# A change to a kernel

A Trainium2 kernel in raw Bass. Each change is traced through the code before it is run; then its result is given, and at the end why.

## The inputs

From the reference program:

~~~python
D_MODEL = 1024
BATCH = 1
SEQ = 256
DEPTH = 2
N_A_LAYERS = DEPTH // 2
N_B_LAYERS = DEPTH - N_A_LAYERS
DIFF_HEADS = 8
DIFF_SUB_DIM = D_MODEL // (2 * DIFF_HEADS)
DIFF_V_DIM = 2 * DIFF_SUB_DIM
SWA_Q_HEADS = 16
SWA_KV_HEADS = 2
SWA_HEAD_DIM = D_MODEL // SWA_Q_HEADS
SWA_GROUP = SWA_Q_HEADS // SWA_KV_HEADS
SWA_KV_WIDTH = SWA_KV_HEADS * SWA_HEAD_DIM
WINDOW = 128
BLOCK = 128
D_FF = 2816
ROPE_THETA = 500000.0
ROT_DIM = SWA_HEAD_DIM // 4
NORM_EPS = 1e-5
kernel_name = "yoco_diffattn_swa_sink_macaron"
_drawn_inputs = setup_inputs
def setup_inputs(seed: int = 0) -> dict:
    key = jax.random.key(seed)
    ks = iter(jax.random.split(key, 40))
    f32 = jnp.float32
    def dense(shape, fan_in):
        return jax.random.normal(next(ks), shape, f32) * (fan_in ** -0.5)
    def gain(shape):
        return 1.0 + 0.02 * jax.random.normal(next(ks), shape, f32)
    def small(shape, s):
        return s * jax.random.normal(next(ks), shape, f32)
    x = jax.random.normal(next(ks), (BATCH, SEQ, D_MODEL), f32)
    offsets = jax.random.randint(next(ks), (BATCH, 1), 0, 4096, dtype=jnp.int32)
    positions = jnp.arange(SEQ, dtype=jnp.int32)[None, :] + offsets
    return {
        "x": x,
        "positions": positions,
        "ln_ffn1": gain((DEPTH, D_MODEL)),
        "ffn1_w_gate": dense((DEPTH, D_MODEL, D_FF), D_MODEL),
        "ffn1_w_up": dense((DEPTH, D_MODEL, D_FF), D_MODEL),
        "ffn1_w_down": dense((DEPTH, D_FF, D_MODEL), D_FF),
        "ln_mix": gain((DEPTH, D_MODEL)),
        "ln_ffn2": gain((DEPTH, D_MODEL)),
        "ffn2_w_gate": dense((DEPTH, D_MODEL, D_FF), D_MODEL),
        "ffn2_w_up": dense((DEPTH, D_MODEL, D_FF), D_MODEL),
        "ffn2_w_down": dense((DEPTH, D_FF, D_MODEL), D_FF),
        "a_w_qkv": dense((N_A_LAYERS, D_MODEL, 3 * D_MODEL), D_MODEL),
        "a_w_o": dense((N_A_LAYERS, D_MODEL, D_MODEL), D_MODEL),
        "a_lambda_q1": small((N_A_LAYERS, DIFF_SUB_DIM), 0.1),
        "a_lambda_k1": small((N_A_LAYERS, DIFF_SUB_DIM), 0.1),
        "a_lambda_q2": small((N_A_LAYERS, DIFF_SUB_DIM), 0.1),
        "a_lambda_k2": small((N_A_LAYERS, DIFF_SUB_DIM), 0.1),
        "a_subln": gain((N_A_LAYERS, DIFF_V_DIM)),
        "b_w_q": dense((N_B_LAYERS, D_MODEL, D_MODEL), D_MODEL),
        "b_b_q": small((N_B_LAYERS, D_MODEL), 0.02),
        "b_sinks": small((N_B_LAYERS, SWA_Q_HEADS), 0.5),
        "b_w_o": dense((N_B_LAYERS, D_MODEL, D_MODEL), D_MODEL),
        "b_b_o": small((N_B_LAYERS, D_MODEL), 0.02),
        "kv_norm": gain((D_MODEL,)),
        "kv_w_k": dense((D_MODEL, SWA_KV_WIDTH), D_MODEL),
        "kv_b_k": small((SWA_KV_WIDTH,), 0.02),
        "kv_w_v": dense((D_MODEL, SWA_KV_WIDTH), D_MODEL),
        "kv_b_v": small((SWA_KV_WIDTH,), 0.02),
        "final_norm": gain((D_MODEL,)),
    }
def setup_inputs(seed=0):
    import zlib
    import numpy as np
    out = dict(_drawn_inputs(seed))
    spreads = {}
    factors = {'ln_ffn1': 4.238,
     'ln_ffn2': 6.343,
     'a_subln': 4.293,
     'b_b_q': 8.0,
     'b_sinks': 28.689,
     'b_b_o': 31.84,
     'kv_norm': 8.0,
     'kv_b_k': 59.708,
     'kv_b_v': 35.688,
     'final_norm': 7.506}
    for name, (base, spread) in spreads.items():
        noise = np.random.default_rng([zlib.crc32(name.encode()), seed]).standard_normal(out[name].shape)
        drawn = base * np.exp(spread * noise) if base else spread * noise
        out[name] = __import__('jax').numpy.asarray(drawn.astype(out[name].dtype))
    for name, factor in factors.items():
        out[name] = (out[name] * factor).astype(out[name].dtype)
    return out
~~~

## The kernel

This version passes the check below. Parts that the changes do not touch are left out, as marked.

~~~python
import math
from contextlib import ExitStack
import numpy as np
import concourse.bass as bass
from concourse import mybir
F32 = mybir.dt.float32
F32R = mybir.dt.float32r
BF16 = mybir.dt.bfloat16
I32 = mybir.dt.int32
ALU = mybir.AluOpType
ACT = mybir.ActivationFunctionType
AX = mybir.AxisListType
P = 128
D = 1024
SEQ = 256
FF = 2816
KT = D // P
NPOS = SEQ // P
BANK = 512
UNIT = 2048
UNITS_HELD = 4
CH = 256
N_CHUNK = FF // CH
FT = FF // P
GU_UNITS = 2 * N_CHUNK
DN_UNITS = FT // 2
FFN_UNITS = GU_UNITS + DN_UNITS
H_BLOCKS = N_CHUNK // 2
H_READS = 4
HEADS = 8
HD = 64
ROT = 16
KVW = 128
# ... lines 34 to 36 left out
SCALE = HD ** -0.5
MASKED = -3.0e38
U_FFN1_0 = 0
U_QKV = U_FFN1_0 + FFN_UNITS
U_WO_A = U_QKV + 12
U_FFN2_0 = U_WO_A + 4
U_KV = U_FFN2_0 + FFN_UNITS
U_FFN1_1 = U_KV + 1
U_WQ = U_FFN1_1 + FFN_UNITS
# ... lines 46 to 51 stand in the diff
    def __init__(self):
        self.n = {}
        self.turn = None
        self.per_turn = {}
    def next(self, key):
        self.n[key] = self.n.get(key, 0) + 1
        return self.last(key)
    def last(self, key):
        n = self.n.get(key, 0)
        if self.turn is not None and key in self.per_turn:
            return self.turn * self.per_turn[key] + n
        return n
    def enter(self, turn, per_turn):
        self.turn, self.per_turn, self.before = turn, per_turn, dict(self.n)
    def leave(self, turns):
        for key in set(self.n) | set(self.per_turn):
# ... lines 68 to 70 left out
        self.turn = None
# ... lines 72 to 75 left out
        part = math.floor(rest / 2.0 ** e) * 2.0 ** e
# ... lines 77 to 79 left out
def trunk(nc, a, out):
    with ExitStack() as ctx:
        def sb(name, shape, dt=F32):
            return ctx.enter_context(nc.sbuf_tensor(name, shape, dt))
        def sem(name):
            return ctx.enter_context(nc.semaphore(name))
        raw = sb("raw", [P, UNITS_HELD, UNIT])
# ... lines 87 to 92 stand in the diff
        hT_hi = sb("hT_hi", [P, FT, SEQ], F32R)
        with nc.sbuf_tensor("att_2", [P, FT * SEQ], F32) as att_2:
            pass
        hT_lo = sb("hT_lo", [P, FT, SEQ], F32R)
# ... lines 97 to 103 stand in the diff
        bkv = sb("bkv", [P, 2 * KVW])
        gsub = sb("gsub", [P, KVW])
        gains = sb("gains", [P, 6 * KT])
# ... lines 107 to 131 left out
        rden = sb("rden", [P, NPOS, HEADS, 2])
        sink_e = sb("sink_e", [P, NPOS, HEADS, 2])
        coef = sb("coef", [P, NPOS, HEADS])
# ... lines 135 to 152 stand in the diff
        x_turned = [[silu[:, pos, :, :].rearrange("p j n -> p (j n)"), h[:, pos, :]] for pos in range(NPOS)]
        x_bounce = nc.dram_tensor("x_bounce", (NPOS, 2, P, BANK), F32).ap()
        x_landed = [[xn[:, pos, BANK * j:BANK * (j + 1)] for j in range(2)] for pos in range(NPOS)]
        k_turned = [[xn[:, pos, BANK * j:BANK * (j + 1)] for j in range(2)] for pos in range(NPOS)]
        k_bounce = nc.dram_tensor("k_bounce", (NPOS, 2, P, BANK), F32).ap()
        last_turned = [h[:, pos, CH:2 * CH] for pos in range(NPOS)]
        last_bounce = nc.dram_tensor("h_last_bounce", (NPOS, P, CH), F32).ap()
        last_landed = [xn[:, pos, BANK:BANK + CH] for pos in range(NPOS)]
        qT = att_2[:, 2 * D:4 * D].rearrange("p (k s) -> p k s", k=HEADS)
        k_wide = [f[:, 4 * D:5 * D] for f in (att_1, att_2)]
# ... lines 163 to 166 left out
        bank = [ctx.enter_context(nc.psum_tensor(f"bank{b}", [P, BANK], F32)) for b in range(8)]
# ... lines 168 to 170 left out
        s_raw = [sem(f"s_raw{i}") for i in range(UNITS_HELD)]
# ... lines 172 to 177 left out
        s_vec = [sem(f"s_vec{i}") for i in range(VEC_RING)]
        s_hi = sem("s_hi")
        s_lo = sem("s_lo")
        s_used = sem("s_used")
        s_filled = sem("s_filled")
        s_read = [sem(f"s_read{b}") for b in range(8)]
# ... lines 184 to 188 left out
        s_lamd = sem("s_lamd")
# ... lines 190 to 209 left out
        s_y_hi = sem("s_y_hi")
        s_y_lo = [sem(f"s_y_lo{i}") for i in range(NPOS)]
        s_hipart = sem("s_hipart")
# ... lines 213 to 218 stand in the diff
        s_dve = sem("s_dve")
        s_pool = sem("s_pool")
        s_rope = sem("s_rope")
# ... lines 222 to 237 left out
        def acc(pos, j):
            return 2 * pos + j
        def slot(u):
            return u % UNITS_HELD
        def own(pos):
            return slice(P * pos, P * (pos + 1))
# ... lines 244 to 309 left out
        def o_bank(layer, pos, j):
            return (((acc(0, 0), acc(1, 1)), (4, 6)), ((acc(0, 0), acc(1, 1)), (acc(1, 0), 6)))[layer][pos][j]
        def o_count(layer, pos, j):
            return 2 * NPOS * layer + half_no(pos, j)
        def kv_bank(pos):
            return (acc(0, 1), 6)[pos]
        def silu_of(pos, j, g):
# ... lines 317 to 322 stand in the diff
            n = VECS.index(name)
            return n % VEC_RING, 16 * (n // VEC_RING + 1)
        filled = {}
        FILLED_PER_TURN = 2
        taken = {}
        def in_sbuf(eng, key):
            b, n = taken[key]
            eng.wait_ge(s_read[b], n)
# ... lines 331 to 340 left out
        def _(pe):
            uses = [0] * 8
            count = [0]
            def take(b, turn=None):
                if turn is not None:
                    pe.wait_ge(s_read[b], turn + uses[b])
                elif uses[b]:
                    pe.wait_ge(s_read[b], uses[b])
                uses[b] += 1
# ... lines 350 to 353 left out
            def note(key, b):
                taken[key] = b, uses[b]
            def unit_ready(u, turn=None):
                pe.wait_ge(s_lo, u + 1 if turn is None else turn * UNITS_HELD + (u + 1))
            def columns_pass(u, half, pos, j, key, turn=None, part=None, name=None):
# ... lines 359 to 371 left out
                for k, i in terms:
# ... lines 373 to 377 left out
                    cols = slice(BANK * k, BANK * (k + 1))
                    xs, ws = ((xT_hi, w_hi), (xT_hi, w_lo), (xT_lo, w_hi))[i]
# ... lines 380 to 383 left out
                if pos == 1:
                    mm.then_inc(s_used, 1)
                elif half == 1:
                    fill(mm, key)
                if half == 1:
                    note((*key, pos), b)
            def last_rows_pass(u, kt0, key):
                for j in range(2):
                    for k in range(2):
                        kt = kt0 + k
                        cols = slice(D * k + BANK * j, D * k + BANK * (j + 1))
                        for i, (lhs, ws) in enumerate(((hT_hi, w_hi), (hT_hi, w_lo), (hT_lo, w_hi))):
                            mm = nc.tensor.matmul(bank[acc(1, j)][:, :], lhs[:, kt, own(1)], ws[:, slot(u), cols],
                                                  start=False, stop=(k == 1 and i == 2))
                    if j == 0:
# ... lines 399 to 410 stand in the diff
                    kt = kt0 + k
                    for j in range(2):
# ... lines 413 to 419 stand in the diff
                        cols = slice(D * k + BANK * j, D * k + BANK * (j + 1))
                        mm = nc.tensor.matmul(bank[acc(pos, j)][:, :], lhs_lo[:, kt, own(pos)],
                                              w_hi[:, slot(u), cols], start=False, stop=(kt == n_kt - 1))
                if part == 0:
                    return
                if pos == 1:
                    mm.then_inc(s_used, 1)
                elif kt == n_kt - 1:
                    fill(mm, key)
# ... lines 429 to 434 stand in the diff
                    mm = nc.tensor.transpose(bank[b][:, P * i:P * (i + 1)], src, ident[:, :])
                fill(mm, key)
                note(key, b)
            def tiles(view, j):
                return [view[:, BANK * j + P * i:BANK * j + P * (i + 1)] for i in range(4)]
            def x_transposes(*key):
                for j, b in enumerate(x_banks(0)):
                    in_sbuf(pe, (*key, 0, j))
# ... lines 443 to 450 left out
            def ffn(f, u0, name, next_name):
# ... lines 452 to 454 left out
                def first_tile(kt, pos):
# ... lines 456 to 459 left out
                    if k == 0:
                        pe.wait_ge(s_first_lo, first_halves().index((pos, u)) + 1)
# ... lines 462 to 518 left out
                def down(ts, pos):
                    for i in ts:
                        if (pos, i) == (1, 2 * H_BLOCKS - 2):
# ... lines 522 to 534 stand in the diff
                    if f == 0:
                        pe.wait_ge(s_gain_rows, 16 * len(RAW))
                        take(6)
                        fill(nc.tensor.transpose(bank[6][:, 0:6 * KT], gain_rows, ident[0:6 * KT, 0:6 * KT]), ("gains",))
                        note(("gains",), 6)
                    if next_name not in FIRST_MOVES:
                        x_transposes("down", f)
                    down((8, 9, 10), 1)
                else:
                    down((8, 9), 1)
                    pe.wait_ge(s_last_lo[1], f + 1)
                    last_rows_pass(u0 + FFN_UNITS - 1, FT - 2, ("down", f))
            def kv_pass(pos):
# ... lines 548 to 554 left out
                for kt in range(KT):
                    cols = slice(w * kt, w * (kt + 1))
# ... lines 557 to 559 left out
                if pos == 0:
                    mm.then_inc(s_used, 1)
# ... lines 562 to 707 left out
            fill(nc.tensor.transpose(bank[2][:, 0:KT], first_rows, ident[0:KT, 0:KT]), ("first",))
# ... lines 709 to 782 left out
        def _(sp):
            def load(u, parts, turn=None):
                if u >= UNITS_HELD:
                    n = u - UNITS_HELD + 1
                    sp.wait_ge(s_lo, n if turn is None else turn * UNITS_HELD + n)
                for i, (dst, src) in enumerate(parts):
                    sp.dma_start(dst, src).then_inc(s_raw[slot(u)], 16)
# ... lines 790 to 801 left out
            def h_last_in(f, pos):
                sp.wait_ge(s_last_bounced[pos], (f + 1) * 16)
                src = last_bounce[pos].rearrange("(a i) (q n) -> q i a n", a=4, q=H_READS)
                for q in range(H_READS):
                    dst = last_landed[pos][32 * q:32 * (q + 1), :].rearrange("p (a n) -> p a n", a=4)
                    sp.dma_start(dst, src[q]).then_inc(s_last_hT[pos], 16)
            def x_moved(name, pos):
# ... lines 809 to 815 left out
                for j in range(2):
                    if name == "kv_norm":
                        out(j)
                    sp.wait_ge(s_x_bounced[pos][j], 16 * (m + 1))
                    src = x_bounce[pos, j].rearrange("(a i) (q n) -> q i a n", a=4, q=H_READS)
                    for q in range(H_READS):
                        dst = x_landed[pos][j][32 * q:32 * (q + 1), :].rearrange("p (a n) -> p a n", a=4)
                        sp.dma_start(dst, src[q]).then_inc(s_x_landed[pos][j], 16)
            def ffn(f, u0, name, w_gate, w_up, w_down, l, *vectors):
                gate = w_gate[l].rearrange("(k p) f -> p k f", p=P)
                up = w_up[l].rearrange("(k p) f -> p k f", p=P)
                def unit(u, half, col, turn=None):
                    dst = raw[:, slot(u), :].rearrange("p (k g c) -> p k g c", k=4, g=2)
                    load(u, [(dst[:, :, i, :], w[:, 4 * half:4 * half + 4, bass.ds(col, CH)])
                             for i, w in enumerate((gate, up))], turn)
                for i, (kt0, kt1) in enumerate(FIRST_PARTS) if f == 0 else ():
                    dst = raw[:, kt0 // 4, BANK * (kt0 % 4):BANK * (kt0 % 4 + kt1 - kt0)].rearrange(
                        "p (k g c) -> p k g c", k=kt1 - kt0, g=2)
                    for g, w in enumerate((gate, up)):
                        if g == 0 or i >= 2:
                            sp.dma_start(dst[:, :, g, :], w[:, kt0:kt1, 0:CH]).then_inc(first_full(i), 16)
# ... lines 837 to 846 left out
                        x_moved(name, 1)
                def down(*ts):
                    view = w_down[l].rearrange("(k p) n -> p k n", p=P)
# ... lines 850 to 856 stand in the diff
                    h_in(f, 0, 0)
                    unit(u0 + 9, 1, 4 * CH)
# ... lines 859 to 861 left out
                    unit(u0 + 11, 1, 5 * CH)
                with sp.Fori(1 if f == 0 else 0, LOOP_TURNS) as turn:
# ... lines 864 to 869 stand in the diff
                    h_out(f, 1, turn)
                    h_in(f, 1, turn)
# ... lines 872 to 880 stand in the diff
                h_out(f, 0, 4)
                down(2, 3)
                h_in(f, 0, 4)
                down(4, 5)
                h_out(f, 1, 4)
                h_in(f, 1, 4)
                for pos in range(NPOS):
                    h_last_out(f, pos)
# ... lines 889 to 895 stand in the diff
                    dst = raw[:, slot(u0 + i), :].rearrange("p (k n) -> p k n", k=2)
                    load(u0 + i, [(dst[:, k, :], view[:, 2 * i + k, :]) for k in range(2)])
            def k_exchanged(pos):
                for j in range(2):
                    sp.wait_ge(s_k_turned, half_no(pos, j))
                    sp.dma_start(k_bounce[pos, j], k_turned[pos][j]).then_inc(s_k_bounced[j], 16)
                for j in range(2):
                    sp.wait_ge(s_k_bounced[j], 16 * (pos + 1))
                    src = k_bounce[pos, j].rearrange("(a i) (q n) -> q i a n", a=4, q=H_READS)
                    own_part = k_wide[j][:, BANK * pos:BANK * (pos + 1)]
                    for q in range(H_READS):
                        dst = own_part[32 * q:32 * (q + 1), :].rearrange("p (a n) -> p a n", a=4)
                        sp.dma_start(dst, src[q]).then_inc(s_k_landed[pos], 16)
            def columns(u0, n_chunks, w, name):
                view = w.rearrange("(k p) n -> p k n", p=P)
                for c in range(n_chunks):
                    for half in range(2):
                        u = u0 + 2 * c + half
                        dst = raw[:, slot(u), :].rearrange("p (k n) -> p k n", k=4)
                        load(u, [(dst[:, 2 * i:2 * i + 2, :],
                                  view[:, 4 * half + 2 * i:4 * half + 2 * i + 2, BANK * c:BANK * (c + 1)])
                                 for i in range(2)])
# ... lines 918 to 928 stand in the diff
                sp.dma_start(x[:, pos, cols], a["x"][0, own(pos), cols]).then_inc(s_x[2 * pos + j], 16)
            load_x(0, 0)
# ... lines 931 to 936 left out
            dst = raw[:, slot(U_KV), :].rearrange("p (k g c) -> p k g c", k=KT, g=2)
            load(U_KV, [(dst[:, :, i, :], a[w].rearrange("(k p) n -> p k n", p=P))
# ... lines 939 to 943 left out
            sp.wait_ge(s_xn, 1)
            sp.dma_start(out[0, own(0), :], xn[:, 0, :]).then_inc(s_out, 16)
            sp.wait_ge(s_xn, 2)
            sp.dma_start(out[0, own(1), BANK:D], xn[:, 1, BANK:D]).then_inc(s_out, 16)
            sp.wait_ge(s_out, 16 * 3)
        @block.gpsimd
        def _(pool):
            t = Tally()
            def link(ins):
                ins.then_inc(s_pool, 1)
                pool.wait_ge(s_pool, t.next("pool"))
# ... lines 955 to 959 left out
            def norm_scale(pos):
                pool.wait_ge(s_ss, t.next("ss"))
# ... lines 962 to 1068 left out
            for pos in range(NPOS):
# ... lines 1070 to 1072 left out
                for e in range(2):
                    ins = nc.gpsimd.tensor_copy(kdup[:, pos, :, e, :], keys)
                ins.then_inc(s_kdup, 1)
            norm_scale(0)
            norm_scale(1)
            for pos in range(NPOS):
                for j in range(2):
                    in_sbuf(pool, ("q_b", j, pos))
                    cols = slice(BANK * j, BANK * (j + 1))
                    rope(xn[:, pos, cols].rearrange("p (g d) -> p g d", d=HD), HEADS, pos).then_inc(s_rope, 1)
# ... lines 1083 to 1089 left out
        def _(act):
            act.dma_start(first_rows, a["ln_ffn1"][0, :].rearrange("(k p) -> k p", p=P)).then_inc(s_first_rows, 16)
            first_up = a["ffn1_w_up"][0].rearrange("(k p) f -> p k f", p=P)
            for kt in range(2):
                act.dma_start(tile_of(raw, kt)[:, CH:2 * CH], first_up[:, kt, 0:CH]).then_inc(first_full(kt), 16)
            def split(u, turn=None):
                if u >= N_UNITS:
                    return
                grow = 0 if turn is None else turn
                act.wait_ge(s_raw[slot(u)], grow * 32 + 32 * (u // UNITS_HELD + 1))
                if u >= UNITS_HELD:
# ... lines 1101 to 1106 stand in the diff
                    if t.last(key):
                        act.wait_ge(done, t.last(key))
            def square(pos, key=None):
                if key is None:
                    for j in range(2):
                        act.wait_ge(s_x[2 * pos + j], 16)
                else:
                    in_sbuf(act, (*key, pos, 1))
# ... lines 1115 to 1118 left out
            def x_hi(name, key=None):
                for j in range(2):
# ... lines 1121 to 1124 left out
                    nc.scalar.activation(x_parts(name)[0][:, 4 * j:4 * j + 4, own(0)],
                                         y_of(name, j).rearrange("p (t s) -> p t s", t=4),
                                         ACT.Copy).then_inc(s_y_hi, 1)
            def landed_hi(name, pos, j):
                act.wait_ge(s_x_landed[pos][j], 16 * H_READS * (move_no(name, pos) + 1))
                for kt in range(4 * j, 4 * j + 4):
                    nc.scalar.activation(squares(x_parts(name)[0], pos, kt), landed_tile(pos, kt), ACT.Copy,
                                         scale=gain_column(name, kt)).then_inc(s_land_hi[pos], 1)
            def ffn(f, u0, name, aside=None):
                def silu_gate(pos, j, g, turn=None):
                    if pos == 0:
                        n = filled["gu", f, g, j]
                        act.wait_ge(s_filled, n if turn is None else turn * FILLED_PER_TURN + n)
                    else:
                        n = u0 + 4 * g + 2 * j + 2
                        act.wait_ge(s_used, n if turn is None else turn * UNITS_HELD + n)
                    nc.scalar.activation(silu_of(pos, j, g), bank[acc(pos, j)][:, 0:CH], ACT.Silu,
                                         scale=rstd[:, pos:pos + 1]).then_inc(s_silu, 1)
                def h_hi(pos, g, turn=0):
                    act.wait_ge(s_hT[pos], (block_no(f, g) + turn) * 16 * H_READS)
                    nc.scalar.activation(hT_hi[:, bass.ds((g + turn) * 4, 4), own(pos)].rearrange("p t (q s) -> p t q s", q=4),
                                         landed[pos].rearrange("p (q t s) -> p t q s", q=4, t=4),
                                         ACT.Copy).then_inc(s_hipart, 1)
                def h_last_hi(pos):
                    act.wait_ge(s_last_hT[pos], (f + 1) * 16 * H_READS)
                    nc.scalar.activation(hT_hi[:, FT - 2:FT, own(pos)].rearrange("p t (q s) -> p t q s", q=4),
                                         last_landed[pos].rearrange("p (q t s) -> p t q s", q=4, t=2),
                                         ACT.Copy).then_inc(s_hipart, 1)
                def turn_of(g, turn=None):
                    if g == 0:
# ... lines 1155 to 1157 left out
                                landed_hi("kv_norm", 1, j)
                        else:
                            landed_hi(name, 1, 0)
                            landed_hi(name, 1, 1)
                    silu_gate(0, 1, g, turn)
                    split(u0 + 4 * g + 4, turn)
                    split(u0 + 4 * g + 5, turn)
                    if g:
                        h_hi(1, g - 1, 0 if turn is None else turn)
# ... lines 1167 to 1172 stand in the diff
                    h_hi(0, g, 0 if turn is None else turn)
                    silu_gate(0, 0, g + 1, turn)
                def first_turn():
# ... lines 1176 to 1189 left out
                else:
                    silu_gate(0, 0, 0)
                    turn_of(0)
# ... lines 1193 to 1209 stand in the diff
                square(0, key)
                split(u0)
                if name == "ln_mix_0":
                    in_sbuf(act, ("gains",))
# ... lines 1214 to 1219 left out
            def copy_bank(dst, b, sem_full, n, scale=1.0):
                act.wait_ge(sem_full, n)
                return nc.scalar.activation(dst, bank[b][:, :], ACT.Copy, scale=scale)
            def transposed(dst, b, key):
                copy_bank(dst, b, s_filled, filled[key]).then_inc(s_read[b], 1)
            def exps(layer, pos, r, cs=(0, 1)):
# ... lines 1226 to 1228 left out
                for c in cs:
                    for i in range(n):
# ... lines 1231 to 1239 left out
                        ins = nc.scalar.activation(p[:, i, c, :], p[:, i, c, :], ACT.Exp,
# ... lines 1241 to 1416 left out
            act.wait_ge(s_ss, t.last("ss"))
            for j in range(2):
                cols = slice(BANK * j, BANK * (j + 1))
# ... lines 1420 to 1424 left out
            nc.scalar.activation(xn[:, 1, 0:BANK], xn[:, 1, 0:BANK], ACT.Copy, scale=rstd[:, 1:2]).then_inc(s_last, 1)
            act.wait_ge(s_last, 1)
            act.dma_start(out[0, own(1), 0:BANK], xn[:, 1, 0:BANK]).then_inc(s_out, 16)
        @block.vector
        def _(dve):
            t = Tally()
            def link(ins):
                ins.then_inc(s_dve, 1)
                dve.wait_ge(s_dve, t.next("dve"))
            def split(u, turn=None):
                if u >= N_UNITS:
                    return
# ... lines 1437 to 1442 stand in the diff
                hi, lo = w_parts(u)
                nc.vector.tensor_tensor(lo[:, cols], raw[:, slot(u), cols], hi[:, cols].bitcast(F32),
                                        ALU.subtract).then_inc((first, s_lo)[part], 1)
            def x_gained(name, key, last=True):
                for j, b in enumerate(x_banks(0)):
                    dve.wait_ge(s_filled, filled[("xT", *key, j)])
                    nc.vector.tensor_tensor(y_of(name, j).rearrange("p (t s) -> p t s", t=4),
                                            bank[b][:, :].rearrange("p (t s) -> p t s", t=4),
                                            gain_of(name, j).unsqueeze(2).to_broadcast([P, 4, P]),
                                            ALU.mult).then_inc(s_read[b] if last else s_y, 1)
            def x_lo(name):
                for j in range(2):
# ... lines 1455 to 1457 left out
                    nc.vector.tensor_tensor(lo, y, hi.bitcast(F32), ALU.subtract).then_inc(s_y_lo[0], 1)
            def landed_lo(name, pos):
                hi, lo = x_parts(name)
                for kt in range(KT):
                    dve.wait_ge(s_land_hi[pos], hi_count(name, pos, kt))
                    ins = nc.vector.scalar_tensor_tensor(out=squares(lo, pos, kt), in0=landed_tile(pos, kt),
# ... lines 1464 to 1466 left out
                    if kt % 4 == 3:
                        ins.then_inc(s_y_lo[pos], 1)
            def residual_turned(key, pos, scale, u_last, u_between=None):
                if pos == 0:
                    dve.wait_ge(s_filled, filled[key])
                else:
                    dve.wait_ge(s_used, u_last + 1)
                for j in range(2):
                    cols = slice(BANK * j, BANK * (j + 1))
# ... lines 1476 to 1514 left out
            def ffn(f, u0, name):
                def mul(pos, j, g=0):
                    dve.wait_ge(s_silu, t.next("silu"))
                    b = acc(pos, j)
                    nc.vector.scalar_tensor_tensor(out=h[:, pos, CH * j:CH * (j + 1)], in0=bank[b][:, CH:2 * CH],
                                                   scalar=rstd[:, pos:pos + 1], in1=silu_of(pos, j, g),
                                                   op0=ALU.mult, op1=ALU.mult).then_inc(s_read[b], 1)
                def h_turned(pos, g, turn=0):
                    b, n = taken["gu", f, g, 1, pos]
                    dve.wait_ge(s_read[b], n + turn)
# ... lines 1525 to 1527 left out
                def h_lo(pos, g, turn=0):
                    dve.wait_ge(s_hipart, t.next("hipart"))
                    tile = bass.ds((g + turn) * 4, 4)
                    nc.vector.tensor_tensor(hT_lo[:, tile, own(pos)].rearrange("p t (q s) -> p t q s", q=4),
                                            landed[pos].rearrange("p (q t s) -> p t q s", q=4, t=4),
                                            hT_hi[:, tile, own(pos)].rearrange("p t (q s) -> p t q s", q=4).bitcast(F32),
                                            ALU.subtract).then_inc(s_hT_lo[pos], 1)
                def h_last_turned(pos):
                    b, n = taken["gu", f, H_BLOCKS, 0, pos]
                    dve.wait_ge(s_read[b], n)
# ... lines 1538 to 1540 left out
                def h_last_lo(pos):
                    dve.wait_ge(s_hipart, t.next("hipart"))
                    tile = hT_hi[:, FT - 2:FT, own(pos)].rearrange("p t (q s) -> p t q s", q=4)
                    nc.vector.tensor_tensor(hT_lo[:, FT - 2:FT, own(pos)].rearrange("p t (q s) -> p t q s", q=4),
                                            last_landed[pos].rearrange("p (q t s) -> p t q s", q=4, t=2),
                                            tile.bitcast(F32), ALU.subtract).then_inc(s_last_lo[pos], 1)
                def turn_of(g, turn=None):
                    if g == 0:
                        landed_lo(name, 1)
                    mul(0, 1)
                    h_turned(0, g, 0 if turn is None else turn)
                    if g == 0 and name == "ln_ffn1_1":
                        landed_lo("kv_norm", 1)
                    split(u0 + 4 * g + 4, turn)
                    split(u0 + 4 * g + 5, turn)
                    if g:
# ... lines 1557 to 1563 stand in the diff
                    split(u0 + 4 * g + 6, turn)
                    split(u0 + 4 * g + 7, turn)
                    mul(1, 1)
                    h_turned(1, g, 0 if turn is None else turn)
                    h_lo(0, g, 0 if turn is None else turn)
# ... lines 1569 to 1585 left out
                    first_turn()
                else:
                    dve.wait_ge(s_rstd, rstd_count(name, 0))
# ... lines 1589 to 1612 stand in the diff
                if (layer, pos, r) == (0, 0, 0):
                    dve.wait_ge(s_mask, 3)
                p = probs[r % 2].rearrange("p (i c k) -> p i c k", i=n, c=2)
# ... lines 1616 to 1619 left out
                for c, b in enumerate(pair(r)):
                    dve.wait_ge(s_filled, filled["scores", layer, pos, r, c])
                    for i in range(n):
                        head = n * r + i
                        least = -MASKED if layer == 0 else negsink[:, 2 * head + c:2 * head + c + 1]
                        ins = nc.vector.tensor_tensor_reduce(p[:, i, c, :], bank[b][:, keys * i:keys * (i + 1)], mask,
                                                             -SCALE, least, ALU.add, ALU.min, negm[:, pos, head, c:c + 1])
                        ins.then_inc(s_negm if i < n - 1 else s_read[b], 1)
# ... lines 1628 to 1632 left out
            def combine(pos, r):
# ... lines 1634 to 1641 left out
                for i in range(n):
                    head = n * r + i
                    ins = nc.vector.scalar_tensor_tensor(out=a_mix[:, r % 2, keys * i:keys * (i + 1)],
# ... lines 1645 to 1647 left out
            def scaled(pos, r):
# ... lines 1649 to 1656 left out
                for c in range(2):
                    if pos == 0:
                        ins = nc.vector.tensor_tensor(p[:, :, c, :], p[:, :, c, :],
# ... lines 1660 to 1906 left out
~~~

## The check

Each version is built for the chip and then run in the instruction-level simulator with its race detector on. The run must end, and the outputs must be finite and agree with the reference within bounds. A version can fail by a data race, a semaphore race, a deadlock, NaN or inf, wrong values, a read of memory that it has not written, or a refusal by the build. The simulator fills memory that was never written with NaN and refuses most reads of bytes that still belong to an earlier tile. The race detector takes semaphore waits and drains, with what follows from them, as order. Queue order serves between TensorE's matmuls and transposes, except in the row-tile case below; on another engine it does not order a compute instruction's write after an earlier compute instruction's read, whatever the distance. It also counts as data races, when nothing orders them, two engines on one PSUM bank and 32-partition quadrant, reads included; two matmuls from different row tiles of one tiling mode into one bank and quadrant; and two Pool instructions in which different Q7 cores both read or both write the same 16 partitions, the cores being counted from each operand's start partition. A wait on an engine's compute instruction covers its earlier compute instructions. Most reads of SBUF or PSUM bytes last written under another tensor's name are refused, padding included.

## Change 1, to the kernel above

~~~diff
--- before.py
+++ after.py
@@ -46,6 +46,10 @@
 U_WO_B = U_WQ + 4
 U_FFN2_1 = U_WO_B + 4
 N_UNITS = U_FFN2_1 + FFN_UNITS
+DN_ORDER = [1, 3, 0, 5, 2, 6, 4, 7, 8, 9, 10]
+SEVEN = [2, 4, 6]
+N_SEVEN = len(SEVEN)
+SEVEN_END = SEVEN[-1] + 1
 VECS = ["b_b_q", "b_b_o", "final_norm"]
 VEC_RING = 3
 class Tally:
@@ -87,6 +91,8 @@
         w_hi = sb("w_hi", [P, UNITS_HELD, UNIT], F32R)
         w_lo = sb("w_lo", [P, UNITS_HELD, UNIT], F32R)
         xT_hi = sb("xT_hi", [P, KT, SEQ], F32R)
+        with nc.sbuf_tensor("t_raw", [P, KT * SEQ], F32) as t_raw:
+            pass
         xT_lo = sb("xT_lo", [P, KT, SEQ], F32R)
         with nc.sbuf_tensor("att_1", [P, FT * SEQ], F32) as att_1:
             pass
@@ -97,7 +103,9 @@
         x = sb("x", [P, NPOS, D])
         xn = sb("xn", [P, NPOS, D])
         junk = sb("junk", [P, D], BF16)
-        vec = sb("vec", [P, VEC_RING, D])
+        with nc.sbuf_tensor("vec", [P, VEC_RING, D], F32) as vec:
+            pass
+        h_sums = sb("h_sums", [P, VEC_RING, 2, BANK], F32R)
         silu = sb("silu", [P, NPOS, 2, CH])
         h = sb("h", [P, NPOS, 2 * CH])
         shared = sb("shared", [P, 1536])
@@ -135,18 +143,22 @@
         oss = sb("oss", [P, NPOS, HEADS])
         oms = sb("oms", [P, NPOS, HEADS])
         orstd = sb("orstd", [P, NPOS, HEADS])
+        t_hi = xT_hi[:, :, :].rearrange("p k s -> p (k s)")
+        t_lo = xT_lo[:, :, :].rearrange("p k s -> p (k s)")
         kvb = shared[:, 0:512].rearrange("p (t n) -> p t n", t=NPOS)
         kdup = shared[:, 512:1024].rearrange("p (t g e d) -> p t g e d", t=NPOS, g=2, e=2)
         kT_b = shared[:, 1024:1536].rearrange("p (g s) -> p g s", g=2)
         a_mix = shared[:, 0:1024].rearrange("p (r n) -> p r n", r=2)
-        lams = vec[:, 2, 0:4 * HD].rearrange("p (i d) -> p i d", i=4)
-        lamp = vec[:, 2, 4 * HD:6 * HD].rearrange("p (i d) -> p i d", i=2)
+        lams = shared[:, 512:512 + 4 * HD].rearrange("p (i d) -> p i d", i=4)
+        lamp = shared[:, 512 + 4 * HD:512 + 6 * HD].rearrange("p (i d) -> p i d", i=2)
         q_a = att_1[:, 0:2 * D].rearrange("p (t n) -> p t n", t=NPOS)
         k_a = att_1[:, 2 * D:4 * D].rearrange("p (t n) -> p t n", t=NPOS)
         v_a = att_2[:, 0:2 * D].rearrange("p (t n) -> p t n", t=NPOS)
         first_rows = shared[0:KT, 0:P]
         first = shared[:, P:P + KT]
         gain_rows = shared[0:6 * KT, 1024:1024 + P]
+        p1_copy, p6_less = [silu[:, pos, :, :].rearrange("p j n -> p (j n)") for pos in range(NPOS)]
+        p5_more = h[:, 0, :]
         turned = [silu[:, pos, :, :].rearrange("p j n -> p (j n)") for pos in range(NPOS)]
         bounce = nc.dram_tensor("h_bounce", (NPOS, P, BANK), F32).ap()
         landed = [xn[:, pos, 0:BANK] for pos in range(NPOS)]
@@ -213,6 +225,14 @@
         s_o_hi = sem("s_o_hi")
         s_wo_half = sem("s_wo_half")
         s_unit_half = sem("s_unit_half")
+        s_h_sums = sem("s_h_sums")
+        s_h_sums_hi = sem("s_h_sums_hi")
+        s_h_sums_lo = sem("s_h_sums_lo")
+        s_t1 = sem("s_t1")
+        s_t_sums = sem("s_t_sums")
+        s_t_hi = sem("s_t_hi")
+        s_t_lo = sem("s_t_lo")
+        s_t_used = sem("s_t_used")
         s_ss = sem("s_ss")
         s_rstd = sem("s_rstd")
         s_xn = sem("s_xn")
@@ -317,6 +337,10 @@
             if (pos, g) == (1, N_CHUNK // 2):
                 return silu[:, 0, 1, :]
             return silu[:, pos, j, :]
+        def seven_no(f, n):
+            return N_SEVEN * f + n + 1
+        def raw_tile(u, k, j):
+            return raw[:, slot(u), D * k + BANK * j:D * k + BANK * (j + 1)]
         def block_no(f, g):
             return H_BLOCKS * f + g + 1
         def vec_of(name):
@@ -399,12 +423,14 @@
                         fill(mm, (*key, 0))
                     note((*key, 1, j), acc(1, j))
                 mm.then_inc(s_used, 1)
-            def rows_pass(u, kt0, n_kt, pos, lhs_hi, lhs_lo, key, part=None, lo_ready=None):
+            def rows_pass(u, kt0, n_kt, pos, lhs_hi, lhs_lo, key, part=None, lo_ready=None, first=None):
+                if first is None:
+                    first = kt0 == 0 and part != 1
                 if pos == 0 and (u, part) == (U_WO_A + 3, 0):
                     pe.wait_ge(s_wo_half, 1)
                 elif pos == 0:
                     unit_ready(u)
-                if kt0 == 0 and part != 1:
+                if first:
                     take(acc(pos, 0))
                     take(acc(pos, 1))
                 for k in range(2) if part is None else (part,):
@@ -413,7 +439,8 @@
                         cols = slice(D * k + BANK * j, D * k + BANK * (j + 1))
                         for i, ws in enumerate((w_hi, w_lo)):
                             nc.tensor.matmul(bank[acc(pos, j)][:, :], lhs_hi[:, kt, own(pos)],
-                                             ws[:, slot(u), cols], start=(kt == 0 and i == 0), stop=False)
+                                             ws[:, slot(u), cols], start=(first and kt == kt0 and i == 0),
+                                             stop=False)
                     if k == 0 and lo_ready:
                         lo_ready()
                     for j in range(2):
@@ -429,6 +456,39 @@
                 if kt == n_kt - 1:
                     for j in range(2):
                         note((*key, pos, j), acc(pos, j))
+            def three(b, lhs, rhs, start=False, stop=False):
+                (l_hi, l_lo), (r_hi, r_lo) = lhs, rhs
+                nc.tensor.matmul(bank[b][:, :], l_hi, r_hi, start=start, stop=False)
+                nc.tensor.matmul(bank[b][:, :], l_hi, r_lo, start=False, stop=False)
+                return nc.tensor.matmul(bank[b][:, :], l_lo, r_hi, start=False, stop=stop)
+            def seven(f, u, n):
+                def a_tile(pos, k):
+                    kt = 2 * DN_ORDER[SEVEN[n]] + k
+                    return hT_hi[:, kt, own(pos)], hT_lo[:, kt, own(pos)]
+                def s_tile(i):
+                    return h_sums[:, n, 0, P * (i - 1):P * i], h_sums[:, n, 1, P * (i - 1):P * i]
+                def b_tile(k, j):
+                    cols = slice(D * k + BANK * j, D * k + BANK * (j + 1))
+                    return w_hi[:, slot(u), cols], w_lo[:, slot(u), cols]
+                def t_tile(i):
+                    cols = slice(BANK * i, BANK * (i + 1))
+                    return t_hi[:, cols], t_lo[:, cols]
+                T2, T4, T3 = range(3)
+                begin, end = n == 0, n == N_SEVEN - 1
+                pe.wait_ge(s_h_sums_lo, seven_no(f, n))
+                pe.wait_ge(s_t_lo, seven_no(f, n))
+                for b in (4, 5, 6, 7) if begin else ():
+                    take(b)
+                three(6, s_tile(3), t_tile(T3), begin, end)
+                three(5, s_tile(2), t_tile(T2), begin, end)
+                three(acc(1, 0), a_tile(1, 1), t_tile(T4)).then_inc(s_t_used, 1)
+                unit_ready(u)
+                three(7, s_tile(1), b_tile(0, 1), begin, end)
+                three(4, a_tile(0, 0), b_tile(0, 0), begin, end)
+                three(acc(0, 0), a_tile(0, 1), b_tile(1, 0))
+                three(acc(0, 1), s_tile(4), b_tile(1, 1)).then_inc(s_used, 1)
+                for b in (4, 5, 6, 7) if end else ():
+                    note(("seven", f, b), b)
             def transposes(srcs, b, key, turn=None):
                 take(b, turn)
                 for i, src in enumerate(srcs):
@@ -522,13 +582,18 @@
                             pe.wait_ge(s_hT_lo[1], block_no(f, H_BLOCKS - 1))
                         if i == DN_UNITS - 1:
                             pe.wait_ge(s_last_lo[pos], f + 1)
-                        rows_pass(u0 + GU_UNITS + i, 2 * i, FT, pos, hT_hi, hT_lo, ("down", f))
+                        rows_pass(u0 + GU_UNITS + i, 2 * DN_ORDER[i], FT, pos, hT_hi, hT_lo, ("down", f),
+                                  first=(i == 0))
                 pe.wait_ge(s_hT_lo[0], block_no(f, H_BLOCKS - 1))
-                down((0, 1, 2), 0)
+                down((0,), 0)
                 pe.wait_ge(s_hT_lo[1], block_no(f, H_BLOCKS - 2))
-                down((0, 1, 2), 1)
-                down((3, 4, 5, 6), 0)
-                down((3, 4, 5, 6), 1)
+                down((0,), 1)
+                for i in range(1, SEVEN_END):
+                    if i in SEVEN:
+                        seven(f, u0 + GU_UNITS + i, SEVEN.index(i))
+                    else:
+                        down((i,), 0)
+                        down((i,), 1)
                 down((7, 8, 9, 10), 0)
                 down((7,), 1)
                 if next_name:
@@ -850,7 +915,9 @@
                     for i in ts:
                         u = u0 + GU_UNITS + i
                         dst = raw[:, slot(u), :].rearrange("p (k n) -> p k n", k=2)
-                        load(u, [(dst[:, k, :], view[:, 2 * i + k, :]) for k in range(2)])
+                        if i - UNITS_HELD in SEVEN:
+                            sp.wait_ge(s_t_sums, seven_no(f, SEVEN.index(i - UNITS_HELD)))
+                        load(u, [(dst[:, k, :], view[:, 2 * DN_ORDER[i] + k, :]) for k in range(2)])
                 if f == 0:
                     h_out(f, 0, 0)
                     unit(u0 + 8, 0, 4 * CH)
@@ -864,6 +931,7 @@
                     h_out(f, 0, turn)
                     for k in range(2):
                         unit(u0 + 8 + k, k, turn * (2 * CH) + 4 * CH, turn)
+                    sp.wait_ge(s_h_sums, turn + N_SEVEN * f + 1)
                     h_in(f, 0, turn)
                     for k in range(2):
                         unit(u0 + 10 + k, k, turn * (2 * CH) + 5 * CH, turn)
@@ -872,9 +940,8 @@
                 h_out(f, 0, 3)
                 for k in range(2):
                     unit(u0 + 20 + k, k, CH * (N_CHUNK - 1))
+                sp.wait_ge(s_h_sums, N_SEVEN * (f + 1))
                 h_in(f, 0, 3)
-                for name in vectors:
-                    vector(name)
                 down(0, 1)
                 h_out(f, 1, 3)
                 h_in(f, 1, 3)
@@ -889,7 +956,13 @@
                 down(6, 7)
                 for pos in range(NPOS):
                     h_last_in(f, pos)
-                down(*range(8, DN_UNITS))
+                down(8, 9)
+                if "b_b_q" in vectors:
+                    vector("b_b_q", u0)
+                down(10)
+                for name in vectors:
+                    if name != "b_b_q":
+                        vector(name, u0)
             def rows(u0, n, w):
                 view = w.rearrange("(k p) n -> p k n", p=P)
                 for i in range(n):
@@ -918,11 +991,10 @@
                         if u == u0 + 3:
                             x_moved(name, 0)
                             x_moved(name, 1)
-            def vector(name):
+            def vector(name, u0):
                 src = {"b_b_q": a["b_b_q"][0:1], "b_b_o": a["b_b_o"][0:1], "final_norm": a["final_norm"].unsqueeze(0)}[name]
                 n = VECS.index(name)
-                if n == 2:
-                    sp.wait_ge(s_lamd, 1)
+                sp.wait_ge(s_used, u0 + GU_UNITS + SEVEN[n] + 1)
                 sp.dma_start(vec[:, n, :], src.to_broadcast([P, D])).then_inc(s_vec[n], 16)
             def load_x(pos, j):
                 cols = slice(BANK * j, BANK * (j + 1))
@@ -1101,6 +1173,16 @@
                     n = u - UNITS_HELD + 1
                     act.wait_ge(s_used, n if turn is None else turn * UNITS_HELD + n)
                 nc.scalar.activation(w_parts(u)[0], raw[:, slot(u), :], ACT.Copy).then_inc(s_hi, 1)
+            def split_with_t1(u, f, n):
+                act.wait_ge(s_t1, seven_no(f, n))
+                split(u)
+            def t_high(f, n):
+                act.wait_ge(s_t_sums, seven_no(f, n))
+                nc.scalar.activation(t_hi[:, 0:3 * BANK], t_raw[:, 0:3 * BANK], ACT.Copy).then_inc(s_t_hi, 1)
+            def h_sums_high(f, turn):
+                act.wait_ge(s_h_sums, turn + seven_no(f, 0))
+                nc.scalar.activation(h_sums[:, bass.ds(turn, 1), 0, :], vec[:, bass.ds(turn, 1), BANK:D],
+                                     ACT.Copy).then_inc(s_h_sums_hi, 1)
             t = Tally()
             def junk_free():
                 for key, done in (("ss", s_ss), ("oss", s_oss)):
@@ -1167,6 +1249,8 @@
                     else:
                         act.wait_ge(s_rstd, rstd_count(name, 1))
                     silu_gate(1, 0, g, turn)
+                    if turn is not None:
+                        h_sums_high(f, turn)
                     split(u0 + 4 * g + 6, turn)
                     split(u0 + 4 * g + 7, turn)
                     silu_gate(1, 1, g, turn)
@@ -1193,17 +1277,23 @@
                 with act.Fori(0, LOOP_TURNS) as turn:
                     turn_of(1, turn)
                 turn_of(4)
-                split(u0 + 24)
+                split_with_t1(u0 + 24, f, 0)
                 split(u0 + 25)
                 silu_gate(1, 0, 5)
-                split(u0 + 26)
+                t_high(f, 0)
+                split_with_t1(u0 + 26, f, 1)
                 h_hi(1, 4)
-                for i in range(27, 30):
-                    split(u0 + i)
+                split(u0 + 27)
+                t_high(f, 1)
+                split_with_t1(u0 + 28, f, 2)
+                split(u0 + 29)
                 h_last_hi(0)
                 h_last_hi(1)
+                t_high(f, 2)
                 for i in range(30, 33):
                     split(u0 + i)
+                act.wait_ge(s_used, u0 + GU_UNITS + SEVEN_END)
+                nc.scalar.activation(p1_copy, bank[4][:, :], ACT.Copy).then_inc(s_read[4], 1)
                 if aside:
                     aside()
             def boundary(key, u0, name):
@@ -1437,6 +1527,64 @@
                 dve.wait_ge(s_hi, u + 1 if turn is None else turn * UNITS_HELD + (u + 1))
                 hi, lo = w_parts(u)
                 nc.vector.tensor_tensor(lo, raw[:, slot(u), :], hi.bitcast(F32), ALU.subtract).then_inc(s_lo, 1)
+            def t_first(f, u, n):
+                dve.wait_ge(s_raw[slot(u)], 32 * (u // UNITS_HELD + 1))
+                nc.vector.tensor_tensor(raw_tile(u, 0, 1), raw_tile(u, 0, 1), raw_tile(u, 0, 0),
+                                        ALU.add).then_inc(s_t1, 1)
+            def t_sums(f, u, n):
+                if n == 0:
+                    dve.wait_ge(s_used, u - SEVEN[0])
+                else:
+                    dve.wait_ge(s_t_used, seven_no(f, n) - 1)
+                dve.wait_ge(s_t1, seven_no(f, n))
+                t2, t4, t3 = [t_raw[:, BANK * i:BANK * (i + 1)] for i in range(3)]
+                link(nc.vector.tensor_tensor(t2, raw_tile(u, 0, 1), raw_tile(u, 1, 1), ALU.add))
+                nc.vector.tensor_tensor(t4, t2, raw_tile(u, 1, 0), ALU.add)
+                nc.vector.tensor_tensor(t3, t2, raw_tile(u, 0, 0), ALU.subtract).then_inc(s_t_sums, 1)
+            def t_low(f, n):
+                dve.wait_ge(s_t_hi, seven_no(f, n))
+                cols = slice(0, 3 * BANK)
+                nc.vector.tensor_tensor(t_lo[:, cols], t_raw[:, cols], t_hi[:, cols].bitcast(F32),
+                                        ALU.subtract).then_inc(s_t_lo, 1)
+            def h_sum(f, turn):
+                def a_tile(pos, k):
+                    return landed[pos].rearrange("p (q t s) -> p t q s", q=4, t=4)[:, k, :, :]
+                def s_raw_tile(i):
+                    return vec[:, bass.ds(turn, 1), BANK + P * (i - 1):BANK + P * i].rearrange(
+                        "p o (q s) -> p (o q) s", q=4)
+                link(nc.vector.tensor_tensor(s_raw_tile(1), a_tile(1, 0), a_tile(1, 1), ALU.subtract))
+                link(nc.vector.tensor_tensor(s_raw_tile(2), a_tile(0, 0), s_raw_tile(1), ALU.subtract))
+                nc.vector.tensor_tensor(s_raw_tile(3), a_tile(1, 0), a_tile(0, 0), ALU.subtract)
+                nc.vector.tensor_tensor(s_raw_tile(4), a_tile(0, 1), s_raw_tile(2),
+                                        ALU.subtract).then_inc(s_h_sums, 1)
+            def h_sum_low(f, turn):
+                dve.wait_ge(s_h_sums_hi, turn + seven_no(f, 0))
+                buf = bass.ds(turn, 1)
+                nc.vector.tensor_tensor(h_sums[:, buf, 1, :], vec[:, buf, BANK:D], h_sums[:, buf, 0, :].bitcast(F32),
+                                        ALU.subtract).then_inc(s_h_sums_lo, 1)
+            def seven_added(f):
+                def counted(ins):
+                    ins.then_inc(s_dve, 1)
+                    t.next("dve")
+                def into_x(pos, j, src, scale):
+                    cols = slice(BANK * j, BANK * (j + 1))
+                    return nc.vector.scalar_tensor_tensor(out=x[:, pos, cols], in0=src, scalar=scale,
+                                                          in1=x[:, pos, cols], op0=ALU.mult, op1=ALU.add)
+                in_sbuf(dve, ("seven", f, 4))
+                nc.vector.tensor_tensor(p6_less, bank[5][:, :], p1_copy, ALU.subtract).then_inc(s_read[5], 1)
+                counted(into_x(0, 0, p1_copy, 0.5))
+                in_sbuf(dve, ("seven", f, 5))
+                nc.vector.tensor_tensor(p5_more, bank[7][:, :], p6_less, ALU.add).then_inc(s_read[7], 1)
+                counted(into_x(1, 0, p6_less, -0.5))
+                in_sbuf(dve, ("seven", f, 7))
+                counted(into_x(0, 1, p5_more, 0.5))
+                counted(into_x(1, 1, p5_more, 0.5))
+                dve.wait_ge(s_dve, t.last("dve"))
+                counted(into_x(1, 0, bank[6][:, :], -0.5))
+                ins = into_x(1, 1, bank[6][:, :], 0.5)
+                ins.then_inc(s_read[6], 1)
+                dve.wait_ge(s_dve, t.last("dve"))
+                in_sbuf(dve, ("seven", f, 6))
             def split_half(u, part, first=s_wo_half):
                 dve.wait_ge(s_hi, u + 1)
                 cols = slice(D * part, D * (part + 1))
@@ -1557,7 +1705,11 @@
                         h_lo(1, g - 1, 0 if turn is None else turn)
                     if g == 0:
                         dve.wait_ge(s_rstd, rstd_count(name, 1))
+                    if turn is not None:
+                        h_sum(f, turn)
                     mul(1, 0)
+                    if turn is not None:
+                        h_sum_low(f, turn)
                     if g == 0 and name == "ln_ffn1_1":
                         dve.wait_ge(s_filled, filled["kv",])
                         add_bias(kvb[:, 1, :], 1, kv_bank(1), 2 * KVW, bkv[:, :])
@@ -1589,24 +1741,35 @@
                     mul(0, 0)
                     turn_of(0)
                 with dve.Fori(0, LOOP_TURNS) as turn:
-                    t.enter(turn, {"silu": 4, "hipart": 2})
+                    t.enter(turn, {"silu": 4, "hipart": 2, "dve": 2})
                     turn_of(1, turn)
                 t.leave(LOOP_TURNS)
                 turn_of(4)
+                t_first(f, u0 + 24, 0)
                 split(u0 + 24)
                 split(u0 + 25)
                 h_last_turned(0)
                 dve.wait_ge(s_turned[1], block_no(f, H_BLOCKS - 1))
                 mul(1, 0, 5)
                 h_last_turned(1)
+                t_sums(f, u0 + 24, 0)
+                t_first(f, u0 + 26, 1)
+                t_low(f, 0)
                 split(u0 + 26)
                 h_lo(1, 4)
-                for i in range(27, 30):
-                    split(u0 + i)
+                split(u0 + 27)
+                t_sums(f, u0 + 26, 1)
+                t_first(f, u0 + 28, 2)
+                t_low(f, 1)
+                split(u0 + 28)
+                split(u0 + 29)
                 h_last_lo(0)
                 h_last_lo(1)
+                t_sums(f, u0 + 28, 2)
+                t_low(f, 2)
                 for i in range(30, 33):
                     split(u0 + i)
+                seven_added(f)
             def maxima(layer, pos, r):
                 n, keys = per_bank(pos), P * (pos + 1)
                 mask = (mask_a, mask_b)[layer][:, 1 - pos:2, :].rearrange("p b k -> p (b k)")
~~~

### Trace

**Step 1. The hunks in order.**
- Constants: `DN_ORDER`, `SEVEN = [2, 4, 6]`, `N_SEVEN = 3`, `SEVEN_END = 7`.
- SBUF: `t_raw` is laid under `xT_lo`. `vec` becomes a released name under `h_sums` (3 x 1024 x 4 = 12288 bytes each).
- Views: `t_hi`, `t_lo`, `p1_copy`, `p6_less`, `p5_more`. `lams` and `lamp` move to `shared` columns 512 to 895.
- Eight new semaphores, from `s_h_sums` to `s_t_used`. Helpers `seven_no`, `raw_tile`.
- PE: `rows_pass` gets `first`. `three` and `seven` use banks 0 to 7. `down` runs in `DN_ORDER`.
- SP: down loads wait on `s_t_sums`. `h_in` waits on `s_h_sums`, in the loop and after it. `vector` moves late and waits on `s_used`.
- ACT: `split_with_t1`, `t_high`, `h_sums_high`, a copy of bank 4.
- DVE: `t_first`, `t_sums`, `t_low`, `h_sum`, `h_sum_low`, `seven_added`. `t.enter` gains `"dve": 2`.

**Step 2. The names under `vec` and `h_sums`.** `h_sum` writes `vec[:, turn, BANK:D]`. ACT reads those bytes as `vec` and writes `h_sums[:, turn, 0, :]`, the lower half. `h_sum_low` then reads the upper half as `vec` and writes it as `h_sums[:, turn, 1, :]`, element onto the same element. PE reads both halves as `h_sums`. Each read finds its own name on the bytes. The later `vector` DMA overwrites buffer n after `s_used >= u0 + 22 + SEVEN[n] + 1`, which is the count of `seven` number n, its last reader.

**Step 3. `lams` in `shared`.** `first_rows` is columns 0 to 127, `first` 128 to 135, `gain_rows` 1024 to 1151. Columns 512 to 895 touch none of them. The instructions that load and read `lams` are in lines left out.

**Step 4. `h_sum` on DVE.** S1 is linked, S2 reads S1 and is linked, and S4 reads S2 after that wait. S3 reads only landed tiles. Two links per turn match `"dve": 2`: turn 0 waits base + 1 and base + 2, turn 2 waits base + 5 and base + 6. The operands are [P, 4, 32] on both sides: `landed` with `[:, k, :, :]`, and the rearranged `vec` slice. A wait on S4's increment covers the earlier reads.

**Step 5. Which block does each turn hold?** `H_BLOCKS` is 11 // 2 = 5. DVE runs `turn_of(0)` (for f = 0 `first_turn()` in its place), then `turn_of(1, turn)` in the loop, then `turn_of(4)`, so the loop has turns 0, 1, 2 and turn t is g = 1 + t. `h_turned(0, 1, turn)` prepares block 1 + t. `h_sum(f, turn)` comes later in that turn and reads `landed`, which must still hold block t. The PE side agrees: `kt = 2 * DN_ORDER[SEVEN[n]]` gives 0, 4, 8, the first tiles of blocks 0, 1, 2.

SP counts otherwise. Its calls are `h_in(f, 0, turn)` for turns 0, 1, 2, then `h_in(f, 0, 3)` and `h_in(f, 0, 4)`: five calls for five blocks, so SP turn t brings in block t. For f = 0, turn 0 is peeled as `h_in(f, 0, 0)`, and the loop starts at 1.

**Step 6. Does the peeled `h_in(f, 0, 0)` need a wait?** It brings in block 0, before any sum of that FFN, so no `h_sum` read is overwritten by it. That closes without a wait.

**Step 7. The value in the looped wait.** The overwrite by block t is safe once blocks 0 to t - 1 are summed: `3f + t` increments. The post-loop wait follows this rule, since block 3 waits for `N_SEVEN * (f + 1)` = 3f + 3. The looped line is `sp.wait_ge(s_h_sums, turn + N_SEVEN * f + 1)`, one more: 3f + t + 1. That count includes the sum of block t itself. Can that sum happen before `h_in(f, 0, t)`?

**Step 8. f = 0, SP turn 1, by hand.**
- SP has issued `h_in(0, 0, 0)`, so `s_hT[0]` ends at 16 * 4 = 64. SP passes `h_out(f, 0, 1)` and units 12 and 13 once units 8 and 9 are split, then waits for `s_h_sums >= 2`.
- DVE turn 0 (`turn_of(1)`): `h_turned(0, 1)`, splits of units 8 and 9, `h_lo(1, 0)`, `h_sum(f, 0)`. `s_h_sums` becomes 1.
- Further on, DVE reaches `h_lo(0, g, turn)` for block 1, which waits for the `hipart` increment of `h_hi(0, 1, 0)`.
- ACT's `h_hi(0, 1, 0)` waits for `s_hT[0] >= (block_no(0, 1) + 0) * 64` = 128.
- Only `h_in(0, 0, 1)` raises `s_hT[0]` from 64 to 128, and it stands after SP's wait.
- The second `s_h_sums` increment is in DVE turn 1, behind that `h_lo` on the same queue.

The cycle is SP (`s_h_sums >= 2`), DVE (`s_hipart`), ACT (`s_hT[0] >= 128`), SP. No timing avoids it. ACT's `h_sums_high` only needs count 1 here, so it is not the blocker.

**Step 9. Could left-out lines undo it?** Lines 859 to 861 lie in the peeled part for f = 0. For f = 1 that part is absent: turn 0 waits for 3 + 0 + 1 = 4 before the FFN's first `h_in`, while FFN 0 gave only 3. `h_sum(1, 0)` lies in DVE's loop behind `h_lo(0, 0)` of `turn_of(0)`, which needs that `h_in`. The same cycle appears there without those lines.

**Step 10. The remaining places, briefly.** In `seven`, banks 4 to 7 are taken once with `begin`, and banks 0 to 3 are accumulated into with `start=False` after `down((0,), pos)` started them. `t_sums` waits `s_used >= u - 2` for n = 0, which is unit u0 + 21, the last gate/up unit, so `xT_lo` is free. The reload of a raw slot waits on `s_t_sums`, which follows the reads of it. The calls naming the `vectors` are left out. None of this is reached before Step 8.

**Step 11. Weighing.** The certain fault is the looped `s_h_sums` wait, one too high, met in the first FFN at SP turn 1. The forecast is a hang, on every schedule.

Verdict before the run: it deadlocks (chance of passing: 3 in 100).

### Result

The version deadlocked.

~~~text
DeadlockException: Deadlock detected!
simulate(): machine quiescent with 5 timeline(s) still parked — deadlock:
  Core 0: ACT waits for SP, SP waits for DVE, DVE waits for ACT.
  The program has branches, so an instruction said to be still to come may never run.
  Core 0: ACT is stuck at I-8237 (FusedRegOps, just before kernel.py:1227): s_hT0 (Sem146) is 64 and must be >= 128. SP I-4015 (DMACopy, kernel.py:863) would add 16, but comes 1 instruction after I-4013, where SP is stuck; 47 more instructions would add to it.
  Core 0: SP is stuck at I-4013 (RegisterAlu, just before kernel.py:863): s_h_sums (Sem184) is 1 and must be >= 2. DVE I-6668 (TensorTensor, kernel.py:1558) adds 1 on each pass of its loop, and DVE is stuck in that loop at I-8270; 3 more instructions would add to it.
  Core 0: DVE is stuck at I-8270 (FusedRegOps, just before kernel.py:1679): s_hipart (Sem180) is 6 and must be >= 7. ACT I-5292 (Activation, kernel.py:1227) adds 1 on each pass of its loop, and ACT is stuck in that loop at I-8237; 30 more instructions would add to it.
  Core 0: PL is stuck at I-4927 (DMACopy, kernel.py:1053): s_last_hT1 (Sem155) is 0 and must be >= 64. SP I-4116 (DMACopy, kernel.py:872) would add 16, but comes 68 instructions after I-4013, where SP is stuck; 15 more instructions would add to it.
  Core 0: PE is stuck at I-335 (RegisterAlu, just before kernel.py:404): s_lo (Sem122) is 12 and must be >= 13. DVE I-6618 (TensorTensor, kernel.py:1529) adds 1 on each pass of its loop, and DVE is stuck in that loop at I-8270; 116 more instructions would add to it.
~~~

## Trying a fix

Steps 7 to 9 found this fault. In the message, SP's line has `s_h_sums` at 1, needing 2; ACT's has `s_hT0` at 64, needing 128; DVE's has `s_hipart` at 6, needing 7. The looped wait must ask for `turn + N_SEVEN * f`.

~~~diff
--- before.py
+++ after.py
@@ -932,5 +932,5 @@
                     for k in range(2):
                         unit(u0 + 8 + k, k, turn * (2 * CH) + 4 * CH, turn)
-                    sp.wait_ge(s_h_sums, turn + N_SEVEN * f + 1)
+                    sp.wait_ge(s_h_sums, turn + N_SEVEN * f)
                     h_in(f, 0, turn)
                     for k in range(2):
~~~

SP turn t now waits for the sums of blocks 0 to t - 1, which DVE finishes before it needs block t. FFN 1 turn 0 waits for 3, already given by FFN 0. Both landed halves stay protected, and the next increment needs the block loaded after the wait, so it cannot race. The risk is a second fault behind the hang, in the products, late vectors or left-out `lams` lines; the printed code shows none, so a pass is likely. Chance of passing: 90 in 100.

The patched version passed the check.

The run confirms that the looped wait alone caused the hang and that no second fault stood behind it in the simulator. It does not cover a chip, where the patched version was not run. The patch cures the fault: `h_in` still waits for the last sum that reads the half it overwrites, and for nothing later. It gives up no part of the change, and the wait after the loop was already right.

## Why change 1 failed

The rule comes from the code: overwriting with block t may wait for the sums of blocks 0 to t - 1, never for that of block t. Before the change, `h_lo` of block t - 1 for pos 0 came ahead of the split that SP's load of unit u0 + 8 + 4t awaits, so in the loop that load protected `landed[0]`. `h_sum` comes after that split. A chip would hang too: the Trainium skill's page on debugging hangs lists unsatisfiable semaphore waits as a cause.

The trace in hindsight. The forecast was right, and the cause is the real one. Steps 7 and 8 decided it, and the run of the patched version bears them out. One side remark needs correcting. Step 10 says of `seven` that "banks 0 to 3 are accumulated into", and step 1 gives it "banks 0 to 7". Its `acc` calls name only `acc(1, 0)`, `acc(0, 0)` and `acc(0, 1)`, banks 2, 0 and 1. Bank 3 is not touched by `seven`; in the down product `rows_pass` and `last_rows_pass` write it. Step 3 left the loading of `lams` to left-out lines, and the loop's three turns in step 5 rest on an unprinted `LOOP_TURNS`. Step 9's FFN 1 case was not reached by the failing run. The trace named no second fault, and the patched version met none.

To carry over. When a wait is added before a buffer refill inside a pipelined loop, count in the first trip whether the awaited increment needs that same refill; the reader of block t must not gate the arrival of block t.
